# A change to a kernel

A Trainium2 kernel in raw Bass. Each change is traced through the code before it is run; then its result is given, and at the end why.

## The inputs

From the reference program:

~~~python
D_MODEL = 1024
BATCH = 1
SEQ = 1024
DEPTH = 2
DEC_BATCH = 1
DEC_SEQ = 32
PAST_LEN = 256
CHUNK = 64
N_AB_LAYERS = (DEPTH + 1) // 2
N_C_LAYERS = DEPTH // 2
A_WIDTH = D_MODEL // 2
B_WIDTH = D_MODEL // 2
B_GROUPS = 8
B_HEAD_DIM = B_WIDTH // B_GROUPS
GMLP_CHUNK = 128
CONV_A_WIDTH = 31
C_WIDTH = D_MODEL
CONV_C_WIDTH = 3
D_FF = 2816
CONV_F_WIDTH = 3
EPS = 1e-6
kernel_name = "hybrid_streaming_conv_gmlp_encoder_step"
_drawn_inputs = setup_inputs
def setup_inputs(seed: int = 0) -> dict:
    key = jax.random.key(seed)
    ks = jax.random.split(key, 24)
    nrm = jax.random.normal
    f32 = jnp.float32
    d = D_MODEL
    return {
        "x_prompt": nrm(ks[0], (BATCH, SEQ, d), f32),
        "x_sample": nrm(ks[1], (DEC_BATCH, DEC_SEQ, d), f32),
        "state_conv_a": 0.5 * nrm(ks[2], (N_AB_LAYERS, DEC_BATCH, CONV_A_WIDTH - 1, A_WIDTH), f32),
        "state_conv_c": nrm(ks[3], (N_C_LAYERS, DEC_BATCH, CONV_C_WIDTH - 1, C_WIDTH), f32),
        "state_ffn": nrm(ks[4], (DEPTH, DEC_BATCH, CONV_F_WIDTH - 1, D_FF), f32),
        "norm_mix": 1.0 + 0.05 * nrm(ks[5], (DEPTH, d), f32),
        "norm_ffn": 1.0 + 0.05 * nrm(ks[6], (DEPTH, d), f32),
        "norm_final": 1.0 + 0.05 * nrm(ks[7], (d,), f32),
        "w_in_ab": nrm(ks[8], (N_AB_LAYERS, d, 2 * A_WIDTH + 2 * B_WIDTH), f32) * d ** -0.5,
        "conv_a_w": nrm(ks[9], (N_AB_LAYERS, CONV_A_WIDTH, A_WIDTH), f32) * CONV_A_WIDTH ** -0.5,
        "conv_a_b": 0.02 * nrm(ks[10], (N_AB_LAYERS, A_WIDTH), f32),
        "ln_a_g": 1.0 + 0.05 * nrm(ks[11], (N_AB_LAYERS, A_WIDTH), f32),
        "ln_a_b": 0.02 * nrm(ks[12], (N_AB_LAYERS, A_WIDTH), f32),
        "ln_v_g": 1.0 + 0.05 * nrm(ks[13], (N_AB_LAYERS, B_WIDTH), f32),
        "ln_v_b": 0.02 * nrm(ks[14], (N_AB_LAYERS, B_WIDTH), f32),
        "ws_b": nrm(ks[15], (N_AB_LAYERS, B_GROUPS, GMLP_CHUNK, GMLP_CHUNK), f32) * GMLP_CHUNK ** -0.5,
        "bs_b": 1.0 + 0.05 * nrm(ks[16], (N_AB_LAYERS, B_GROUPS, GMLP_CHUNK), f32),
        "w_out_ab": nrm(ks[17], (N_AB_LAYERS, A_WIDTH + B_WIDTH, d), f32) * (A_WIDTH + B_WIDTH) ** -0.5,
        "w_in_c": nrm(ks[18], (N_C_LAYERS, d, 3 * C_WIDTH), f32) * d ** -0.5,
        "conv_c_w": nrm(ks[19], (N_C_LAYERS, CONV_C_WIDTH, C_WIDTH), f32) * CONV_C_WIDTH ** -0.5,
        "w_out_c": nrm(ks[20], (N_C_LAYERS, C_WIDTH, d), f32) * C_WIDTH ** -0.5,
        "w_up": nrm(ks[21], (DEPTH, d, 2 * D_FF), f32) * d ** -0.5,
        "conv_f_w": nrm(ks[22], (DEPTH, CONV_F_WIDTH, D_FF), f32) * CONV_F_WIDTH ** -0.5,
        "w_down": nrm(ks[23], (DEPTH, D_FF, d), f32) * D_FF ** -0.5,
    }
def setup_inputs(seed=0):
    import zlib
    import numpy as np
    out = dict(_drawn_inputs(seed))
    spreads = {}
    factors = {'conv_a_b': 2.819, 'ln_a_b': 5.895, 'ln_v_b': 3.01}
    for name, (base, spread) in spreads.items():
        noise = np.random.default_rng([zlib.crc32(name.encode()), seed]).standard_normal(out[name].shape)
        drawn = base * np.exp(spread * noise) if base else spread * noise
        out[name] = __import__('jax').numpy.asarray(drawn.astype(out[name].dtype))
    for name, factor in factors.items():
        out[name] = (out[name] * factor).astype(out[name].dtype)
    return out
~~~

## The kernel

This version passes the check below. Parts that the changes do not touch are left out, as marked.

~~~python
import numpy as np
import concourse.bass as bass
from concourse import mybir
from contextlib import ExitStack
F32 = mybir.dt.float32
F32R = mybir.dt.float32r
ALU = mybir.AluOpType
ACT = mybir.ActivationFunctionType
P = 128
D = 1024
SEQ = 1024
DEC = 32
# ... lines 13 to 16 left out
KD = D // P
SAMPLE = SEQ
COLS = SEQ + DEC
CUTS = (0, 352, 704, COLS)
CH = CUTS[1]
REST = COLS - CUTS[2]
GAP = 2
GAP_COLS = COLS + GAP
ROW_TILES = 9
# ... lines 26 to 54 left out
FINAL_ROWS = [[(CUTS[c] + 88 * t, 88) for t in range(4)] for c in range(3)]
# ... lines 56 to 71 left out
ROW_REST = COLS - 8 * P
# ... lines 73 to 116 left out
    after = []
# ... lines 118 to 143 left out
    at, after = DONE0[2], []
# ... lines 145 to 157 left out
def evacuated(job):
    return job + 1 if job < JOB_V[0] else job - 7
# ... lines 160 to 167 left out
def build(nc, x_in, slabs, consts_in, mix_in, bs_in, lnv_in, y_out, a_state, c_state, f_state, v_out):
    with ExitStack() as ctx:
# ... lines 170 to 188 left out
        r_rows, _ = place("r_rows", COLS)
        sumsq = r_rows
# ... lines 191 to 213 left out
        bn = ab_small(tail_hi, ROW_TILES * 6)
        mv = ab_small(tail_hi, ROW_TILES * 2)
        var_eps = ab_small(tail_hi, ROW_TILES)
        rstd = ab_small(tail_hi, ROW_TILES)
        neg_mean = ab_small(tail_hi, ROW_TILES)
# ... lines 219 to 225 left out
        psum = ctx.enter_context(nc.psum_tensor("psum", [P, 8, 512], F32))
# ... lines 227 to 238 left out
        def chunk(c):
            return slice(CUTS[c], CUTS[c + 1])
# ... lines 241 to 261 left out
        tmp = [work[:, i * COLS:(i + 1) * COLS] for i in range(2)]
# ... lines 263 to 267 left out
        v_rows = x[:, 0:ROW_TILES * AW].rearrange("p (t f) -> p t f", t=ROW_TILES)
        at = ROW_TILES * AW
# ... lines 270 to 280 left out
        def xs(buf, kp, which, cols=HALF):
# ... lines 282 to 322 left out
        tile_done = sem("tile_done")
        tile_evacuated = sem("tile_evacuated")
        xg_hi_ready = sem("xg_hi_ready")
        xg_ready = sem("xg_ready")
        square_ready = sem("square_ready")
# ... lines 328 to 331 left out
        r_spread = sem("r_spread")
        r_ready = sem("r_ready")
# ... lines 334 to 349 left out
        early_sum = sem("early_sum")
# ... lines 351 to 389 left out
        def _(sp):
# ... lines 391 to 411 left out
            sp.wait_ge(xg_ready, KD)
# ... lines 413 to 420 left out
            sp.wait_ge(tile_evacuated, evacuated(JOB_S[3]))
# ... lines 422 to 445 left out
            for c in range(3):
                for first, end in ((0, 2), (2, DVE_Y), (DVE_Y, KD)):
# ... lines 448 to 451 left out
                    cols = chunk(c)
# ... lines 453 to 456 left out
        def _(pe):
# ... lines 458 to 463 left out
            def bank(pset, c):
                return psum[:, 3 * pset + c, 0:CUTS[c + 1] - CUTS[c]]
            def up_part(pset, slab, ks):
                last = None
                for k in ks:
                    for c in range(3):
                        cols = chunk(c)
                        last = split_product(bank(pset, c), tile_at(slab, k), hi_t[:, k, cols], lo_t[:, k, cols],
                                             k == 0, k == KD - 1)
                return last
            def banks_free(job):
                if JOB_V[0] <= job - 2 <= JOB_VT[3]:
                    pe.wait_ge(v_evacuated, job - 2 - JOB_V[0] + 1)
                elif job >= 2:
                    pe.wait_ge(tile_evacuated, evacuated(job - 2))
            def c_banks_free(job):
                pe.wait_ge(tile_evacuated, c_read(job - 2))
            def slab_ready(p, n):
                pe.wait_ge(weights_ready, LAST_STEP[n] + 1)
                return plain_ring(p, n)
            def up_job(p, job, n, pset, fresh=False):
                (banks_free if p == 0 else c_banks_free)(job)
                slab = slab_ready(p, n)
                if not fresh:
                    up_part(pset, slab, range(KD)).then_inc(tile_done, 1)
                else:
                    for k in range(KD):
                        pe.wait_ge(xg_ready, KD * p + k + 1)
                        last = up_part(pset, slab, [k])
                    last.then_inc(tile_done, 1)
            def down_tile(pset, slab, i, k, slot, n_k):
                for c in range(3):
                    cols = chunk(c)
                    last = split_product(bank(pset, c), tile_at(slab, i), ah[slot][:, cols], al[slot][:, cols],
                                         k == 0, k == n_k - 1)
                return last
            def rms_stats(p, out):
                for t in range(ROW_TILES):
                    n = P if t < 8 else ROW_REST
                    last = nc.tensor.matmul(out[0:n, t:t + 1], sumsq[:, t * P:t * P + n], one[:],
                                            start=True, stop=True)
                last.then_inc(stats_ready, 1)
            def rms_spread(p, rest):
                pe.wait_ge(r_col_ready, p + 1)
                for t in range(ROW_TILES):
                    n = P if t < 8 else ROW_REST
                    out = psum[:, 6 + t // 4, (t % 4) * P:(t % 4 + 1) * P] if t < 8 else rest
                    last = nc.tensor.matmul(out, r_col[:, t:t + 1].to_broadcast([P, P]), ident[:, 0:n],
                                            start=True, stop=True)
# ... lines 513 to 528 stand in the diff
                pe.wait_ge(v_evacuated, JOB_V[c] - JOB_V[0] + 1)
                banks_free(job)
                for t in range(8):
                    nc.tensor.transpose(psum[:, s + t // 4, (t % 4) * P:(t % 4 + 1) * P],
                                        tmp[c % 2][:, t * P:(t + 1) * P], ident[:])
                nc.tensor.transpose(psum[0:DEC, s + 2, 0:P], tmp[c % 2][:, SAMPLE:SAMPLE + DEC],
                                    ident[:]).then_inc(tile_done, 1)
            def mix(c):
                job = JOB_S[c]
                s = 3 * (job % 2)
                banks_free(job)
                for h in range(2):
                    g = 2 * c + h
                    rows = slice(64 * h, 64 * h + 64)
                    for n in range(8):
                        nc.tensor.matmul(psum[rows, s + n // 4, (n % 4) * P:(n % 4 + 1) * P],
                                         v_rows[:, n, 64 * g:64 * g + 64], mix_w[:, g, :],
                                         start=True, stop=True)
                    nc.tensor.matmul(psum[rows, s + 2, DEC:DEC + P], ones, mix_w[:, g, :],
                                     start=True, stop=True)
                    nc.tensor.matmul(psum[rows, s + 2, 0:DEC], v_rows[0:DEC, 8, 64 * g:64 * g + 64],
                                     mix_w[0:DEC, g, 0:DEC], start=True, stop=True)
                    last = nc.tensor.matmul(psum[rows, s + 2, DEC + P:2 * DEC + P], ones[0:DEC, :],
                                            mix_w[0:DEC, g, 0:DEC], start=True, stop=True)
                last.then_inc(tile_done, 1)
            def a_rows(t):
                if t == 0:
                    pe.wait_ge(a_conv_done, 8)
                if t >= 2:
                    pe.wait_ge(row_stats, ROW_TILES + t - 1)
                n = P if t < 8 else DEC
                at_col = t * P if t < 8 else AO_SAMPLE
                for c in range(4):
                    last = nc.tensor.transpose(psum[0:n, 6 + t % 2, c * P:(c + 1) * P],
                                               a_out[c][:, at_col:at_col + n], ident[:])
                last.then_inc(a_rows_ready, 1)
            def spread_ln(n, col, job):
                b0 = 3 * ((job - 1) % 2)
                pe.wait_ge(tile_evacuated, evacuated(job - 1))
                if n == 0:
                    pe.wait_ge(neg_mean_ready, 2)
                    pe.wait_ge(row_stats, 2 * ROW_TILES)
                else:
                    pe.wait_ge(ln_copied, 1)
                for t in range(ROW_TILES):
                    k = P if t < 8 else DEC
                    out = psum[:, 6 + t // 4, (t % 4) * P:(t % 4 + 1) * P] if t < 8 else \
                        psum[:, b0, CH + 2:CH + 2 + DEC]
# ... lines 577 to 579 left out
            def a_statistics(m, k):
                step = 4 * m + k
                if ROWS_STEP <= step < ROWS_STEP + ROW_TILES:
# ... lines 583 to 602 left out
            pe.wait_ge(v_ready, ROW_TILES)
# ... lines 604 to 607 left out
            for m in range(KD):
                slab = slab_ready(0, 16 + m // 2)
                banks_free(JOB_DOWN_B + m)
# ... lines 611 to 618 left out
            for m in range(KD):
                slab = slab_ready(0, 20 + m // 2)
                banks_free(JOB_DOWN_A + m)
# ... lines 622 to 640 left out
            def first_pair(p):
# ... lines 642 to 649 left out
                for kp in range(KP):
                    pe.wait_ge(xg_ready, KD * p + 2 * kp + 1)
                    block_product(a11, X_B11, x_bank, kp, kp == 0, False)
                    block_product(a11, X_B12, Y_BANK, kp, kp == 0, False)
                    pe.wait_ge(xg_ready, KD * p + 2 * kp + 2)
# ... lines 655 to 661 left out
                rms_stats(p, psum[:, 7, 0:ROW_TILES])
# ... lines 663 to 669 left out
                rms_spread(p, psum[:, Y_BANK, 300:300 + ROW_REST])
# ... lines 671 to 673 left out
            def pair(p, b, q):
# ... lines 675 to 685 left out
                if second:
                    pe.wait_ge(r_ready, 2 * (p + 1))
# ... lines 688 to 747 left out
            for q in range(2):
                for m in range(KD):
                    job = 12 + 8 * q + m
                    slab = slab_ready(2, SLAB0[2] + 12 + 2 * q + m // 4)
                    c_banks_free(job)
# ... lines 753 to 759 left out
            for m in range(KD):
                slab = slab_ready(2, SLAB0[2] + 28 + m // 2)
                c_banks_free(40 + m)
                if m == 0:
                    for i in range(2):
                        if i == 1:
                            c_banks_free(41)
# ... lines 767 to 782 left out
            def chunk_spread(c):
                if c:
                    pe.wait_ge(r_ready, 8 + c)
                pe.wait_ge(r_col_ready, 5 + c)
                for t, (at, rows) in enumerate(FINAL_ROWS[c]):
                    at -= CUTS[c]
# ... lines 789 to 791 left out
                last.then_inc(r_spread, 1)
            unit = ("down", FF_BLOCKS - 1)
            for c in range(3):
                cols = chunk(c)
                width = CUTS[c + 1] - CUTS[c]
# ... lines 797 to 815 left out
        def _(pool):
# ... lines 817 to 838 left out
            def early_squares(k, p, m, parts=square, cols=slice(0, COLS)):
                pool.wait_ge(square_ready, KD * p + m + 1)
                if m > 1:
                    pool.wait_ge(early_sum, POOL_SUMS * k + m - 1)
                nc.gpsimd.tensor_tensor(sumsq[:, cols], (parts[0] if m == 1 else sumsq)[:, cols],
                                        parts[m][:, cols], ALU.add).then_inc(early_sum, 1)
            def r_of_frames(p):
                pool.wait_ge(mean_sq_ready, p + 1)
                nc.gpsimd.tensor_tensor(r_col[:, 0:ROW_TILES], mean_sq[:, 0:ROW_TILES], minus_half[:, 0:ROW_TILES],
# ... lines 848 to 854 left out
                        if c >= 2:
                            pool.wait_ge(a_conv_done, 2 * (c - 1))
                        a = tap_prod[(POOL_TAPS * c) % 2]
                    else:
                        pool.wait_ge(a_pool_sum, (POOL_TAPS - 1) * c + i - 1)
                        a = pool_sum[c % 2]
                    nc.gpsimd.tensor_tensor(pool_sum[c % 2], a, tap_prod[(POOL_TAPS * c + i) % 2],
                                            ALU.add).then_inc(a_pool_sum, 1)
            def row_rstd(n):
                pool.wait_ge(var_ready, n)
                nc.gpsimd.tensor_tensor(rstd, var_eps, minus_half[:, 0:ROW_TILES], ALU.pow).then_inc(rstd_ready, 1)
            def last_down(p, n0):
                lo(p - 1, n0 + 1)
                early_squares(p, p, 1, t_sq)
                lo(p - 1, n0 + 2)
                early_squares(p, p, 2, t_sq)
                early_squares(p, p, 3, t_sq)
                lo(p - 1, n0 + 3)
            def t4_lo(s, kp):
                pool.wait_ge(t_hi, 3 * (KP * s + kp) + 3)
                nc.gpsimd.tensor_tensor(xs(xs_lo, kp, X_T4), t4[kp], xs(xs_hi, kp, X_T4).bitcast(F32),
                                        ALU.subtract).then_inc(t4_ready, 1)
            def ffn(p):
                s = p // 2
                entry_lo(p, 0, 0, 0, 1, 2, 3)
                if p == 1:
                    pool.wait_ge(stored, 16)
                t4_lo(s, 0)
                t4_lo(s, 1)
                r_of_frames(p)
                entry_lo(p, 0, 1, 0)
                t4_lo(s, 2)
                entry_lo(p, 0, 1, 1)
                t4_lo(s, 3)
                entry_lo(p, 0, 1, *range(2, GROUPS))
                for unit in UNITS[2:]:
                    if unit[0] == "pair":
                        entry_lo(p, unit[1], unit[2], *range(GROUPS))
                    else:
                        for i in range(2):
# ... lines 895 to 900 stand in the diff
            lo(0, 2)
            for slot in range(2, 19):
                lo(0, slot + 1)
                for c, first, end in A_PLAN.get(slot, ()):
                    pool_taps(c, first, end)
                if slot == 10:
                    row_rstd(1)
                if slot == 16 + (ROWS_STEP + ROW_TILES) // 8:
                    row_rstd(2)
            for c in (2, 3):
                pool.wait_ge(ln_copied, 1)
                nc.gpsimd.tensor_tensor(a_out[c], a_out[c], tap_prod[0], ALU.mult).then_inc(a_scaled_pool, 1)
            lo(0, 20)
            last_down(1, 20)
            ffn(1)
            for m in (1, 2, 3):
                early_squares(2, 2, m)
            n0 = SLAB0[2]
            lo(2, n0)
            lo(2, n0 + 1)
            r_of_frames(2)
            for n in range(n0 + 2, n0 + 29):
                lo(2, n)
            last_down(3, n0 + 28)
            ffn(3)
            def chunk_r(c):
                pool.wait_ge(mean_sq_ready, 5 + c)
                n = slice(4 * c, 4 * c + len(FINAL_ROWS[c]))
                nc.gpsimd.tensor_tensor(r_col[:, n], mean_sq[:, n], minus_half[:, n], ALU.pow).then_inc(r_col_ready, 1)
            def chunk_y(c):
                cols = chunk(c)
                pool.wait_ge(r_ready, 9 + c)
                for m in range(DVE_Y, KD):
                    pool.wait_ge(x_scaled, (KD - DVE_Y) * c + m - DVE_Y + 1)
                    nc.gpsimd.tensor_tensor(x_t[:, m, cols], x_t[:, m, cols], r_rows[:, cols],
                                            ALU.mult).then_inc(y_ready_pool, 1)
            for c in range(3):
                cols = chunk(c)
                early_squares(4 + c, 4 + c, 1, end_square, cols)
                early_squares(4 + c, 4 + c, 2, end_square, cols)
# ... lines 941 to 950 left out
        def _(act):
            def split_hi(p, n):
# ... lines 953 to 956 left out
                nc.scalar.activation(w_hi[:, plain_ring(p, n)], raw_at(n), ACT.Copy).then_inc(weights_hi, 1)
            def down_hi(p, b, i):
# ... lines 959 to 962 left out
                nc.scalar.activation(w_hi[:, ring(p, unit, i)], raw_at(n), ACT.Copy).then_inc(weights_hi, 1)
            def entry_hi(p, b, q, *entries):
                unit = ("pair", b, q)
                sums = 4 * ((2 * FF_BLOCKS - 1) * (p // 2) + 2 * b + q - 1)
                for i in entries:
# ... lines 968 to 973 left out
                    nc.scalar.activation(w_hi[:, ring(p, unit, i)], entry(p, b, q, i),
                                         ACT.Copy).then_inc(weights_hi, 1)
# ... lines 976 to 979 left out
                                     scale=cst("gain", p * KD + m)).then_inc(xg_hi_ready, 1)
            def make_xg(p, m, read):
                act.wait_ge(tile_evacuated, read)
                xg_high(p, m)
                nc.scalar.activation(square[m], x_t[:, m, :], ACT.Square).then_inc(square_ready, 1)
            def tap_products(c, first, end):
                for i in range(first, end):
                    if i == 0:
                        act.wait_ge(ab_const_loaded, 16)
                        act.wait_ge(glu_written, 4 * (c + 2))
                    n = POOL_TAPS - 1
                    used = n * c - 1 if i == 0 else n * c if i == 1 else n * c + max(1, i - 2)
                    if used > 0:
                        act.wait_ge(a_pool_sum, used)
                    k = DVE_TAPS + i
                    nc.scalar.activation(tap_prod[(POOL_TAPS * c + i) % 2], a_in[c][:, k:k + AO_COLS], ACT.Identity,
                                         scale=cst("conv_a_w", c * TAPS_A + k)).then_inc(a_tap_product, 1)
            def sample_products(c, first, end):
                if c >= 2:
                    act.wait_ge(a_acc_s, c - 1)
                for k in range(first, end):
                    src = a_in[c][:, AO_SAMPLE + k:AO_SAMPLE + k + DEC]
                    w = cst("conv_a_w", c * TAPS_A + k)
                    out = s_prod[c % 2][:, k * DEC:(k + 1) * DEC]
                    if k == 0:
                        nc.scalar.activation(out, src, ACT.Identity, scale=w,
                                             bias=cst("conv_a_b", c)).then_inc(s_product, 1)
                    else:
                        nc.scalar.activation(out, src, ACT.Identity, scale=w).then_inc(s_product, 1)
            def sigmoid_gate(c):
                act.wait_ge(tile_evacuated, evacuated(JOB_A[c] + 1))
                nc.scalar.activation(tmp[1], tmp[1], ACT.Sigmoid).then_inc(sigmoid_done, 1)
            def first_squares(*tiles):
                for m in tiles:
                    nc.scalar.activation(square[m], x_t[:, m, :], ACT.Square).then_inc(square_ready, 1)
            act.wait_ge(consts_made, 3)
            nc.scalar.activation(var_eps, ones[:, 0:ROW_TILES], ACT.Copy).then_inc(var_eps_set, 1)
            hi(0)
            act.wait_ge(gains_loaded, 16)
# ... lines 1019 to 1033 stand in the diff
                if c == 0:
                    act.wait_ge(glu_written, 16)
                if c >= 2:
                    act.wait_ge(tile_done, JOB_VT[c - 2] + 1)
                b = 3 * (job % 2)
                nc.scalar.activation(tmp[c % 2][:, 0:CUTS[2]].rearrange("p (c n) -> p c n", c=2),
                                     psum[:, b:b + 2, 0:CH], ACT.Copy)
                nc.scalar.activation(tmp[c % 2][:, chunk(2)], psum[:, b + 2, 0:REST],
                                     ACT.Copy).then_inc(v_evacuated, 1)
            def v_rows_out_of_psum(c):
                job = JOB_VT[c]
                s = 3 * (job % 2)
                act.wait_ge(tile_done, job + 1)
                nc.scalar.activation(v_rows[:, 0:8, c * P:(c + 1) * P],
                                     psum[:, s:s + 2, :].rearrange("p a (b f) -> p (a b) f", f=P), ACT.Copy)
                nc.scalar.activation(v_rows[0:DEC, 8, c * P:(c + 1) * P], psum[0:DEC, s + 2, 0:P],
                                     ACT.Copy).then_inc(v_evacuated, 1)
            def v_norm():
                act.wait_ge(neg_mean_ready, 1)
                for t in reversed(range(ROW_TILES)):
                    n = P if t < 8 else DEC
                    nc.scalar.activation(v_rows[0:n, t, :], v_rows[0:n, t, :], ACT.Identity,
                                         scale=rstd[0:n, t:t + 1],
                                         bias=neg_mean[0:n, t:t + 1]).then_inc(v_ready, 1)
            def b_hi(c):
                act.wait_ge(tile_evacuated, evacuated(JOB_S[c] + 1))
                nc.scalar.activation(ah[c], tmp[0], ACT.Copy).then_inc(act_hi_ready, 1)
            for slot in range(2, 19):
                if slot in (7, 8, 9, 10):
                    v_out_of_psum(slot - 7)
                if slot == 10:
                    v_rows_out_of_psum(2)
                hi(slot + 1)
                if slot in (2, 4, 6):
                    sigmoid_gate(slot // 2 - 1)
                if slot in (8, 9):
                    v_rows_out_of_psum(slot - 8)
                if slot == 10:
                    v_rows_out_of_psum(3)
                if slot == 12:
# ... lines 1074 to 1082 left out
            def ln_out_of_psum(n, b0):
                dst = tap_prod[n]
                act.wait_ge(ln_spread, n + 1)
                nc.scalar.activation(dst[:, 0:SEQ], psum[:, 6:8, :].rearrange("p a b -> p (a b)"), ACT.Copy)
                nc.scalar.activation(dst[:, AO_SAMPLE:AO_SAMPLE + DEC], psum[:, b0, CH + 2:CH + 2 + DEC],
                                     ACT.Copy).then_inc(ln_copied, 1)
# ... lines 1089 to 1097 left out
            for c in range(4):
# ... lines 1099 to 1105 left out
                nc.scalar.activation(ah[c][:, 0:SEQ], a_out[c][:, 0:SEQ], ACT.Copy)
                nc.scalar.activation(ah[c][:, SAMPLE:SAMPLE + DEC], a_out[c][:, AO_SAMPLE:AO_SAMPLE + DEC],
                                     ACT.Copy).then_inc(act_hi_ready, 1)
            def last_down(p, n0, read):
                for m in range(KD):
# ... lines 1111 to 1115 left out
                    if m > 4:
                        act.wait_ge(early_sum, POOL_SUMS * p + m - 4)
# ... lines 1118 to 1131 left out
            def t_high(p, kp):
                made = 4 * (KP * (p // 2) + kp)
                for i, (at, t) in enumerate(((X_T2, t2), (X_T3, t3), (X_T4, t4))):
                    act.wait_ge(t_made, made + 2 + i)
                    nc.scalar.activation(xs(xs_hi, kp, at), t[kp], ACT.Copy).then_inc(t_hi, 1)
            def first_pair(p):
# ... lines 1138 to 1147 left out
                nc.scalar.activation(two(g[:, 2:2 + HALF]), halves_of(X_BANKS[0]), ACT.Copy).then_inc(part_copied, 1)
                at = 2 + HALF
                nc.scalar.activation(g[:, at:at + PART], psum[:, Y_BANK, 0:PART], ACT.Copy)
                nc.scalar.activation(g[:, at + PART:2 + SEQ], psum[:, Y_BANK + 1, 0:split],
                                     ACT.Copy).then_inc(part_copied, 1)
                nc.scalar.activation(g[:, 2 + SAMPLE + GAP:2 + GAP_COLS], psum[:, Y_BANK + 1, split:PART],
                                     ACT.Copy).then_inc(part_copied, 1)
# ... lines 1155 to 1158 left out
            def t1_high(p):
                act.wait_ge(tile_done, group_done(p, 0, 0, FIRST_DONE))
                for kp in range(KP):
                    nc.scalar.activation(xs(xs_hi, kp, X_T1), t1[kp], ACT.Copy).then_inc(t1_hi, 1)
            def hidden_hi(p, b, q):
# ... lines 1164 to 1170 left out
                nc.scalar.activation(ah[slot], prod[q], ACT.Copy).then_inc(act_hi_ready, 1)
# ... lines 1172 to 1178 left out
            def pair(p, at):
# ... lines 1180 to 1196 left out
                nc.scalar.activation(two(half(prod[q], 1)), halves_of(x_bank), ACT.Copy).then_inc(part_copied, 1)
# ... lines 1198 to 1204 left out
                nc.scalar.activation(two(half(prod[q], 0)), halves_of(x_bank), ACT.Copy).then_inc(part_copied, 1)
# ... lines 1206 to 1208 left out
                nc.scalar.activation(two(half(prod[q], 1)), halves_of(Z_BANK), ACT.Copy).then_inc(part_copied, 1)
# ... lines 1210 to 1235 left out
            last_down(1, 20, lambda m: evacuated(JOB_DOWN_A + m))
# ... lines 1237 to 1243 left out
            def c_hidden_hi(c):
                a = ACT0[2] + c
                act.wait_ge(product_done, a - ACT0[1] + 1)
                nc.scalar.activation(ah[c % 4], c_prod[c % 2], ACT.Copy).then_inc(act_hi_ready, 1)
# ... lines 1248 to 1259 left out
            for c in range(3):
                cols = chunk(c)
# ... lines 1262 to 1270 left out
        def _(dve):
            def wide_banks(pset):
                return psum[:, 3 * pset:3 * pset + 2, 0:CH]
            def rest_bank(pset, at=0, end=REST):
                return psum[:, 3 * pset + 2, at:end]
            def wide(ap):
                return ap[:, 0:CUTS[2]].rearrange("p (c n) -> p c n", c=2)
            def times_r(done, pset, out):
                dve.wait_ge(tile_done, done)
                dve.tensor_tensor(wide(out), wide_banks(pset), wide(r_rows), ALU.mult)
                dve.tensor_tensor(out[:, chunk(2)], rest_bank(pset), r_rows[:, chunk(2)],
                                  ALU.mult).then_inc(tile_evacuated, 1)
            def late_squares(k, p, m, parts=square, cols=slice(0, COLS)):
# ... lines 1284 to 1289 left out
                if m == KD - 1:
                    dve.wait_ge(squares_summed, n + 3)
                    dve.wait_ge(early_sum, POOL_SUMS * (k + 1))
                    dve.tensor_tensor(sumsq[:, cols], sumsq[:, cols], part, ALU.add).then_inc(squares_summed, 1)
            def xg_low(p, m):
                dve.wait_ge(xg_hi_ready, KD * p + m + 1)
                dve.scalar_tensor_tensor(lo_t[:, m, :], x_t[:, m, :], cst("gain", p * KD + m),
                                         hi_t[:, m, :].bitcast(F32), ALU.mult,
                                         ALU.subtract).then_inc(xg_ready, 1)
            def add_down(done, before, pset, m, loaded=None):
# ... lines 1300 to 1304 left out
                dve.tensor_tensor(x_t[:, m, chunk(2)], rest_bank(pset), x_t[:, m, chunk(2)],
                                  ALU.add).then_inc(tile_evacuated, 1)
            def ab_add(job, m):
                add_down(job + 1, evacuated(job - 1), job % 2, m, loaded=32)
            def c_add(job, m):
                add_down(c_done(job), c_read(job - 1), job % 2, m)
            def ff_add(p, b, m):
                add_down(down_done(p, b, m), down_read(p, b, m) - 1, m % 2, m)
            def mean_square(p, sums):
                dve.wait_ge(stats_ready, p + 1)
                dve.tensor_scalar(mean_sq[:, 0:8], sums[:, 0:8], 1.0 / D, EPS, ALU.mult, ALU.add)
                dve.tensor_scalar(mean_sq[0:ROW_REST, 8:9], sums[0:ROW_REST, 8:9], 1.0 / D, EPS, ALU.mult,
                                  ALU.add).then_inc(mean_sq_ready, 1)
            def copy_r(p, rest):
                dve.wait_ge(r_spread, p + 1)
                dve.tensor_copy(r_rows[:, 0:1024], psum[:, 6:8, :].rearrange("p a b -> p (a b)")).then_inc(r_ready, 1)
                dve.tensor_copy(r_rows[:, 1024:COLS], rest).then_inc(r_ready, 1)
                dve.wait_ge(r_ready, 2 * (p + 1))
            def rms(p):
                mean_square(p, psum[:, 0, CH + 2:CH + 2 + ROW_TILES])
                copy_r(p, psum[:, 0, CH + 30:CH + 30 + ROW_REST])
            def conv_start(t, par, w_at, w_name, state_at, state_name, new, new_at):
                g = conv_in[par]
                last_frames = g[:, 992:GAP_COLS + 2].rearrange("p (a b) -> p a b", b=34)[:, :, 32:34]
                dve.tensor_scalar(new[:, new_at:new_at + 4].rearrange("p (a b) -> p a b", a=2), last_frames,
                                  1.0, None, ALU.mult).then_inc(state_saved, 1)
                dve.tensor_scalar(g[:, 2 + SEQ:2 + SEQ + GAP], cst(state_name, state_at, 2), 1.0, None,
                                  ALU.mult).then_inc(history_set, 1)
                dve.wait_ge(history_set, t + 1)
                dve.tensor_scalar(conv_out[par], g[:, 0:GAP_COLS], cst(w_name, w_at), None,
                                  ALU.mult).then_inc(conv_tap, 1)
            def conv_more(t, par, w_at, w_name, k):
                dve.wait_ge(conv_tap, t * 3 + k)
                dve.scalar_tensor_tensor(conv_out[par], conv_in[par][:, k:k + GAP_COLS], cst(w_name, w_at + k),
                                         conv_out[par], ALU.mult, ALU.add).then_inc(conv_tap, 1)
            def low(out, src, high):
                return dve.tensor_tensor(out, src, high.bitcast(F32), ALU.subtract)
            dve.wait_ge(gains_loaded, 16)
            dve.memset(mean_sq[:], 1.0)
            dve.memset(mv, 0.0).then_inc(pad_cleared, 1)
            for m in range(KD):
                xg_low(0, m)
            for m in range(5, KD):
                late_squares(0, 0, m)
            dve.wait_ge(squares_summed, DVE_SUMS)
# ... lines 1350 to 1356 stand in the diff
                if k < DVE_TAPS:
                    w = cst("conv_a_w", c * TAPS_A + k)
                    src = a_in[c][:, k:k + SEQ]
                if k == 0:
                    dve.wait_ge(glu_written, 4 * (c + 2))
                    if c:
                        dve.wait_ge(a_conv_done, 2 * c)
                    b = cst("conv_a_b", c)
                    dve.tensor_scalar(conv_acc, src, w, b, ALU.mult, ALU.add).then_inc(a_tap, 1)
                elif k < DVE_TAPS:
                    dve.wait_ge(a_tap, DVE_TAPS * c + k)
                    dve.scalar_tensor_tensor(conv_acc, src, w, conv_acc, ALU.mult, ALU.add).then_inc(a_tap, 1)
                else:
                    dve.wait_ge(s_product, DVE_TAPS * (c + 1))
                    dve.tensor_reduce(conv_s, s_prod[c % 2].rearrange("p (k n) -> p n k", k=DVE_TAPS),
                                      mybir.AxisListType.X, ALU.add).then_inc(a_acc_s, 1)
                    dve.wait_ge(a_tap, DVE_TAPS * (c + 1))
                    dve.wait_ge(a_acc_s, c + 1)
                    dve.wait_ge(a_pool_sum, (POOL_TAPS - 1) * (c + 1))
                    part = pool_sum[c % 2]
                    dve.tensor_tensor(a_out[c][:, 0:SEQ], conv_acc, part[:, 0:SEQ], ALU.add).then_inc(a_conv_done, 1)
                    dve.tensor_tensor(a_out[c][:, AO_SAMPLE:AO_SAMPLE + DEC], conv_s,
                                      part[:, AO_SAMPLE:AO_SAMPLE + DEC], ALU.add).then_inc(a_conv_done, 1)
            def taps(first, end):
                for step in range(first, end):
                    tap(step // (DVE_TAPS + 1), step % (DVE_TAPS + 1))
            def glu(c):
                a = a_in[c]
                dve.wait_ge(sigmoid_done, c + 1)
                dve.tensor_tensor(a[:, HA:HA + SEQ], tmp[0][:, 0:SEQ], tmp[1][:, 0:SEQ],
                                  ALU.mult).then_inc(glu_written, 1)
                dve.tensor_tensor(a[:, A_COLS - DEC:A_COLS], tmp[0][:, SAMPLE:SAMPLE + DEC],
                                  tmp[1][:, SAMPLE:SAMPLE + DEC], ALU.mult).then_inc(glu_written, 1)
                if c == 0:
                    dve.wait_ge(ab_const_loaded, 16)
                dve.tensor_copy(a[:, HA + SEQ:HA + SEQ + HA], cst("state_a", c * HA, HA)).then_inc(glu_written, 1)
                dve.wait_ge(glu_written, 4 + 4 * c + 3)
                last_frames = a[:, 992:A_COLS].rearrange("p (a b) -> p a b", b=62)[:, :, 32:62]
                dve.tensor_copy(new_a[:, c * 2 * HA:(c + 1) * 2 * HA].rearrange("p (a b) -> p a b", a=2),
                                last_frames).then_inc(glu_written, 1)
# ... lines 1397 to 1405 left out
                                         ALU.mult).then_inc(neg_mean_ready, 1)
            def v_statistics():
                dve.wait_ge(v_evacuated, 8)
                dve.wait_ge(var_eps_set, 1)
                for t in range(ROW_TILES):
                    row_moment(t, t, v_rows[0:P if t < 8 else DEC, t, :])
                dve.wait_ge(row_moments, ROW_TILES)
                dve.scalar_tensor_tensor(var_eps[:, 0:8], mean_sq[:, 0:8], EPS, mv_t[:, 0:8, 1], ALU.mult, ALU.add)
                dve.scalar_tensor_tensor(var_eps[0:DEC, 8:9], mean_sq[0:DEC, 8:9], EPS, mv_t[0:DEC, 8:9, 1],
                                         ALU.mult, ALU.add).then_inc(var_ready, 1)
            def v_sample():
                dve.wait_ge(v_ready, ROW_TILES)
                dve.wait_ge(mix_loaded, 48)
                dve.tensor_tensor(lnv_g, lnv_g, v_rows[0:DEC, 8, :], ALU.mult).then_inc(v_sample_ready, 1)
                dve.wait_ge(v_sample_ready, 1)
                dve.tensor_tensor(lnv_g, lnv_g, lnv_b, ALU.add).then_inc(v_sample_ready, 1)
            def mixed(c):
                s = 3 * (JOB_S[c] % 2)
                g, b = cst("ln_v_g", c), cst("ln_v_b", c)
                dve.wait_ge(tile_done, JOB_S[c] + 1)
                dve.scalar_tensor_tensor(mix_bias[:, 0:P], psum[:, s + 2, DEC:DEC + P], b, mix_b[:, c, :],
                                         ALU.mult, ALU.add).then_inc(mix_bias_ready, 1)
                dve.scalar_tensor_tensor(mix_bias[:, P:P + DEC], psum[:, s + 2, DEC + P:2 * DEC + P], b,
                                         mix_b[:, c, 0:DEC], ALU.mult, ALU.add).then_inc(mix_bias_ready, 1)
                dve.wait_ge(mix_bias_ready, 2 * (c + 1))
                dve.scalar_tensor_tensor(tmp[1][:, 0:SEQ].rearrange("p (n i) -> p n i", i=P),
                                         psum[:, s:s + 2, :].rearrange("p a (b i) -> p (a b) i", i=P), g,
                                         mix_bias[:, 0:P].rearrange("p (a i) -> p a i", a=1).to_broadcast([P, 8, P]),
                                         ALU.mult, ALU.add)
                dve.scalar_tensor_tensor(tmp[1][:, SAMPLE:SAMPLE + DEC], psum[:, s + 2, 0:DEC], g,
                                         mix_bias[:, P:P + DEC], ALU.mult, ALU.add).then_inc(tile_evacuated, 1)
                dve.wait_ge(tile_evacuated, evacuated(JOB_S[c]))
                dve.tensor_tensor(tmp[1], tmp[1], r_rows[:], ALU.mult).then_inc(mix_times_r, 1)
            def gated_b(c):
                job = JOB_S[c] + 1
                dve.wait_ge(tile_done, job + 1)
                dve.wait_ge(mix_times_r, c + 1)
                dve.tensor_tensor(wide(tmp[0]), wide_banks(job % 2), wide(tmp[1]), ALU.mult)
                dve.tensor_tensor(tmp[0][:, chunk(2)], rest_bank(job % 2), tmp[1][:, chunk(2)],
                                  ALU.mult).then_inc(tile_evacuated, 1)
# ... lines 1446 to 1452 stand in the diff
            ab_times_r(2, tmp[0])
            taps(3, 9)
            ab_times_r(3, tmp[1])
            taps(9, 11)
            glu(1)
            taps(11, 14)
            ab_times_r(4, tmp[0])
            taps(14, 20)
            ab_times_r(5, tmp[1])
            taps(20, 22)
            glu(2)
            dve.wait_ge(mix_loaded, 48)
            dve.memset(mix_w[64:P, :, 0:64], 0.0).then_inc(mask_set, 1)
            taps(22, 51)
            v_statistics()
            taps(51, 53)
            neg_mean_rstd(1)
            ab_times_r(14, tmp[0])
            taps(53, 58)
            v_sample()
            ab_times_r(15, tmp[1])
            taps(58, 60)
            glu(3)
            for c in range(4):
                step = 60 + 6 * c
                mixed(c)
                taps(step, step + 5)
                gated_b(c)
                if c < 3:
                    taps(step + 5, step + 6)
                b_low(c)
            taps(83, 84)
            ab_add(JOB_DOWN_B, 0)
            taps(84, 4 * (DVE_TAPS + 1))
            ab_add(JOB_DOWN_B + 1, 1)
            for t in range(ROW_TILES):
                dve.wait_ge(a_rows_ready, t + 1)
                row_moment(ROW_TILES + t, t, psum[0:P if t < 8 else DEC, 6 + t % 2, :])
                m = (ROWS_STEP + t) // 4
                if (ROWS_STEP + t) % 4 == 3:
                    ab_add(JOB_DOWN_B + m, m)
            dve.wait_ge(row_moments, 2 * ROW_TILES)
# ... lines 1495 to 1544 left out
            def normed_low(p, m):
                dve.wait_ge(xg_hi_ready, KD * p + m + 1)
                dve.scalar_tensor_tensor(normed_tile(xs_lo, m), x_t[:, m, :], cst("gain", p * KD + m),
                                         normed_tile(xs_hi, m).bitcast(F32), ALU.mult,
                                         ALU.subtract).then_inc(xg_ready, 1)
# ... lines 1550 to 1589 left out
            def first_pair(p):
# ... lines 1591 to 1599 left out
                mean_square(p, psum[:, 7, 0:ROW_TILES])
                sums(p, 0, 1, 2)
                combine(p, 3)
                copy_r(p, psum[:, Y_BANK, 300:300 + ROW_REST])
                dve.wait_ge(part_copied, 3 * n + 3)
                dve.tensor_tensor(g[:, 2:2 + SEQ], g[:, 2:2 + SEQ], r_rows[:, 0:SEQ], ALU.mult).then_inc(tile_evacuated, 1)
                sample = g[:, 2 + SAMPLE + GAP:2 + GAP_COLS]
                dve.tensor_tensor(sample, sample, r_rows[:, SAMPLE:COLS], ALU.mult).then_inc(tile_evacuated, 1)
# ... lines 1608 to 1615 left out
                for i, bank in enumerate((Z_BANK, X_BANKS[0])):
                    dve.tensor_tensor(two(half(prod[0], i)), halves_of(bank), two(half(r_rows[:], i)),
# ... lines 1618 to 1620 left out
            def gate_second_half(p, b, q):
# ... lines 1622 to 1626 left out
                dve.tensor_tensor(g[:, at:at + PART], psum[:, x_bank, 0:PART], r_rows[:, HALF:HALF + PART], ALU.mult)
                dve.tensor_tensor(g[:, at + PART:2 + SEQ], psum[:, x_bank + 1, 0:split],
                                  r_rows[:, HALF + PART:SEQ], ALU.mult)
                dve.tensor_tensor(g[:, 2 + SAMPLE + GAP:2 + GAP_COLS], psum[:, x_bank + 1, split:PART],
                                  r_rows[:, SAMPLE:COLS], ALU.mult).then_inc(tile_evacuated, 1)
# ... lines 1632 to 1644 left out
            def pair(p, at):
# ... lines 1646 to 1670 left out
                dve.tensor_tensor(g0, g0, r_rows[:, 0:HALF], ALU.mult).then_inc(gate_scaled, 1)
# ... lines 1672 to 1681 left out
                dve.tensor_tensor(prod[q], prod[q], r_rows[:], ALU.mult).then_inc(up_scaled, 1)
# ... lines 1683 to 1729 left out
            rms(2)
# ... lines 1731 to 1770 left out
            def chunk_add(c, m):
                cols = chunk(c)
# ... lines 1773 to 1775 left out
                dve.tensor_tensor(x_t[:, m, cols], psum[:, n % 6, 0:CUTS[c + 1] - CUTS[c]], x_t[:, m, cols],
# ... lines 1777 to 1783 left out
            def chunk_r(c):
                dve.wait_ge(r_spread, 5 + c)
                dve.tensor_copy(r_rows[:, chunk(c)], psum[:, 6, 0:CUTS[c + 1] - CUTS[c]]).then_inc(r_ready, 1)
                dve.wait_ge(r_ready, 9 + c)
            def chunk_y(c, first, end):
                cols = chunk(c)
                for m in range(first, end):
                    dve.scalar_tensor_tensor(x_t[:, m, cols], x_t[:, m, cols], cst("gain", 4 * KD + m),
                                             r_rows[:, cols], ALU.mult, ALU.mult).then_inc(y_ready, 1)
            def chunk_squares(c, m):
                late_squares(4 + c, 4 + c, m, end_square, chunk(c))
# ... lines 1795 to 1905 left out
~~~

## The check

Each version is built for the chip and then run in the instruction-level simulator with its race detector on. The run must end, and the outputs must be finite and agree with the reference within bounds. A version can fail by a data race, a semaphore race, a deadlock, NaN or inf, wrong values, a read of memory that it has not written, or a refusal by the build. The simulator fills memory that was never written with NaN and refuses most reads of bytes that still belong to an earlier tile.

## Change 1, to the kernel above

~~~diff
--- before.py
+++ after.py
@@ -513,16 +513,22 @@
                 last.then_inc(r_spread, 1)
             def phase_start(p):
                 slab = SLAB0[p]
-                early, late = (4, 6) if p == 0 else (0, 5)
                 up_job(p, 0, slab, 0, fresh=True)
-                (banks_free if p == 0 else c_banks_free)(1)
+                if p:
+                    c_banks_free(1)
                 ring1 = slab_ready(p, slab + 1)
-                up_part(1, ring1, range(0, early))
+                if p == 0:
+                    up_part(1, ring1, range(0, 5))
+                    pe.wait_ge(tile_evacuated, evacuated(0))
                 pe.wait_ge(squares_summed, DVE_SUMS * (p + 1))
                 rms_stats(p, psum[:, 0, CH + 2:CH + 2 + ROW_TILES])
-                up_part(1, ring1, range(early, late))
-                rms_spread(p, psum[:, 0, CH + 30:CH + 30 + ROW_REST])
-                up_part(1, ring1, range(late, KD)).then_inc(tile_done, 1)
+                if p == 0:
+                    up_part(1, ring1, range(5, KD)).then_inc(tile_done, 1)
+                    rms_spread(p, psum[:, 3, CH + 30:CH + 30 + ROW_REST])
+                else:
+                    up_part(1, ring1, range(0, 5))
+                    rms_spread(p, psum[:, 0, CH + 30:CH + 30 + ROW_REST])
+                    up_part(1, ring1, range(5, KD)).then_inc(tile_done, 1)
             def turn_v(c):
                 job = JOB_VT[c]
                 s = 3 * (job % 2)
@@ -895,6 +901,7 @@
                             split_lo_halves(step_of(p, unit, i), ring(p, unit, i), raw_at(slab_of(p, unit, i)))
             lo(0, 0)
             lo(0, 1)
+            pool.wait_ge(xg_ready, KD)
             for m in (1, 2, 3):
                 early_squares(0, 0, m)
             r_of_frames(0)
@@ -1019,15 +1026,19 @@
             for m in range(KD):
                 act.wait_ge(x_loaded[m], 16)
                 xg_high(0, m)
-                if m == 0:
-                    first_squares(0)
-                if m == 2:
-                    first_squares(1)
+                if m == KD - 2:
                     hi(1)
-                if m == 3:
-                    first_squares(2)
-            first_squares(*range(3, KD))
+            first_squares(*range(KD))
+            act.wait_ge(tile_done, 1)
+            act.wait_ge(early_sum, 1)
+            nc.scalar.activation(tmp[0][:, 0:CUTS[2]].rearrange("p (c n) -> p c n", c=2), psum[:, 0:2, 0:CH], ACT.Copy)
+            nc.scalar.activation(tmp[0][:, chunk(2)], psum[:, 2, 0:REST], ACT.Copy).then_inc(tile_evacuated, 1)
             hi(2)
+            act.wait_ge(r_spread, 1)
+            nc.scalar.activation(r_rows[:, 0:1024], psum[:, 6:8, :].rearrange("p a b -> p (a b)"),
+                                 ACT.Copy).then_inc(r_ready, 1)
+            nc.scalar.activation(r_rows[:, 1024:COLS], psum[:, 3, CH + 30:CH + 30 + ROW_REST],
+                                 ACT.Copy).then_inc(r_ready, 1)
             def v_out_of_psum(c):
                 job = JOB_V[c]
                 act.wait_ge(tile_done, job + 1)
@@ -1350,7 +1361,7 @@
             for c in range(4):
                 dve.memset(a_in[c][:, 0:HA], 0.0).then_inc(glu_written, 1)
             dve.wait_ge(pad_cleared, 1)
-            rms(0)
+            mean_square(0, psum[:, 0, CH + 2:CH + 2 + ROW_TILES])
             def ab_times_r(job, out):
                 times_r(job + 1, job % 2, out)
             def tap(c, k):
@@ -1446,7 +1457,9 @@
             def b_low(c):
                 dve.wait_ge(act_hi_ready, c + 1)
                 low(al[c], tmp[0], ah[c]).then_inc(act_ready, 1)
-            ab_times_r(0, tmp[0])
+            dve.wait_ge(r_ready, 2)
+            dve.wait_ge(tile_evacuated, evacuated(0))
+            dve.tensor_tensor(tmp[0], tmp[0], r_rows[:], ALU.mult)
             ab_times_r(1, tmp[1])
             glu(0)
             taps(0, 3)
~~~

### Trace

1. Hunks in diff order.
 - PE `phase_start`: the k split of job 1 changes. For p = 0 there is a new wait on `tile_evacuated` before the stats in bank 0, and the spread's remainder moves from bank 0 to bank 3, after `tile_done`.
 - Pool: a new wait `xg_ready >= KD` before the first early squares.
 - ACT: the order of squares and `hi(1)` changes. New copies go from banks 0-2 to `tmp[0]` (incrementing `tile_evacuated`), and from banks 6, 7, 3 to `r_rows` (incrementing `r_ready` twice).
 - DVE: `rms(0)` shrinks to `mean_square(0)`, dropping `copy_r(0)`.
 - DVE: `ab_times_r(0, tmp[0])` becomes two waits and an SBUF multiply in place.

2. The PE for p = 0. The removed `banks_free(1)` tests `JOB_V[0] <= -1` and `job >= 2`. Job 1 meets neither, so no wait is lost. Job 0 fills banks 0, 1, 2 and sets `tile_done` 1. Job 1 accumulates k = 0..4 in banks 3, 4, 5, then PE waits for `evacuated(0)` = 1. `rms_stats` writes bank 0, columns 354..362. Job 1 finishes k = 5..7, giving `tile_done` 2. Every k appears once, with k = 0 as start and k = 7 as stop.

3. For p = 2 the old values were early 0, late 5. `up_part(1, ring1, range(0, 0))` issued nothing. The new branch issues stats, k 0..4, spread into bank 0, k 5..7, which is the same sequence. `rms(2)` still reads the remainder at bank 0, columns 382..413, so reader and writer agree.

4. Does the spread in bank 3 hurt job 1? The remainder has `ROW_REST` = 1056 - 1024 = 32 columns, at 382..413, outside job 1's 0..351 and below 512. The Trainium skill's PSUM page says a first matmul clears the written-bits of the whole bank but not the data. Job 1's last accumulation was issued earlier and PE matmuls complete in order, so no partial sum remains to be overwritten.

5. Could DVE read bank 3 for job 1 while the spread writes it, since `tile_done` 2 comes before the spread? `ab_times_r(1, tmp[1])` stands after `dve.wait_ge(r_ready, 2)`. Those two increments come from ACT copies issued after `r_spread` 1, and the second is the copy out of bank 3 itself. Both the PE write and the ACT read of bank 3 are therefore complete before DVE enters. The bank conflict is closed.

6. Bank 0: ACT reads banks 0-2 after `tile_done` 1, while PE works in banks 3-5. The stats writes wait for `tile_evacuated` 1, which is carried by the second ACT copy. ACT is FIFO, so the first copy is done too. DVE reads the stats after `stats_ready` 1. Job 2 rewrites bank 0 only after `rms_spread`, which waited for `r_col_ready` 1, itself after `mean_sq_ready` 1, carried by the last stats read. Closed.

7. Job 2 now finds `tile_evacuated` 1 already met. Formerly that count also covered the copy of the remainder out of bank 0, but the remainder now lies in bank 3. Job 3, which writes bank 3, waits for `evacuated(1)` = 2, from DVE after `r_ready` 2. PE next writes banks 6 and 7 in `a_rows`, after `a_conv_done` 8, a DVE count beyond `r_ready` 2.

8. Who else owns `tmp[0]`, a part of `work`? The layout of `square` is left out. ACT waits `early_sum` 1, meaning Pool has finished reading `square[0]` and `square[1]`. If `square[0]` lies under `tmp[0]`, this is exactly the needed wait. A later square there, or DVE's partial sum from `late_squares`, would not be covered by it, but no printed line places one there. ACT's own write of `square[0]` precedes the Pool sum through `square_ready`.

9. `sumsq` and `r_rows` are the same bytes. Pool's last write is `early_sum` 3, DVE's final sum waits on it, and PE reads after `squares_summed` reaches `DVE_SUMS`. ACT writes after `r_spread` 1, issued on PE behind the stats matmuls. The chain Pool, DVE, PE, ACT is complete. Row r is written whole: 0..1023 from banks 6-7 and 1024..1055 from bank 3.

10. Semaphores with two incrementing engines. `tile_evacuated`: ACT makes 1, and DVE waits for 1 before `ab_times_r(1)` makes 2. `r_ready`: ACT makes 1 and 2, DVE waits for 2, and any later `copy_r` starts from there with 2(p + 1) unchanged. No wait can be met by the wrong increment. The total per semaphore is as before, since `times_r` gave one for job 0 and `copy_r(0)` gave two.

11. Is the in-place product in `tmp[0]` visible to `glu(0)` without its own increment? DVE waits `r_ready` 2 and `evacuated(0)`, multiplies, then runs `ab_times_r(1)`, whose last instruction makes `tile_evacuated` 2. DVE is FIFO, so the earlier multiply has completed by then. `sigmoid_gate(0)` waits for the count of `JOB_A[0] + 1`, and `glu(0)` waits for `sigmoid_done` 1. With job 0 and 1 as the first pair, the chain passes through count 2.

12. Deadlock. ACT: `hi(0)`, eight `xg_high` with `hi(1)` at m = 6, eight squares, `tile_done` 1. That count needs `lo(0,0)` and `xg_ready` 1..8, neither behind the new ACT waits. Pool: `lo(0,1)` needs `hi(1)`, already issued; then `xg_ready` 8; then `square_ready` 2, 3, 4. ACT gets `early_sum` 1 and copies. PE passes to stats, DVE to `mean_sq_ready`, Pool to `r_col_ready`, PE to `r_spread`, ACT to `r_ready` 2. `hi(2)` now stands in front of the r copies. Its internal waits are left out. It stood after the squares before as well, and PE reaches both `tile_done` 1 and 2 without anything behind it. If it waits for slab 0's slot, `tile_done` 1 suffices. No visible cycle.

13. Operands. ACT reads `psum[:, 0:2, 0:CH]` as [128, 2, 352] into `tmp[0][:, 0:704]`, then [128, 352] into the rest. The r copy is [128, 1024], then [128, 32]. All are PSUM reads on ACT with SBUF writes, legal by the skill's PSUM page. The DVE multiply has [128, 1056] on all three operands. Values: (psum) times r equals the former fused product.

14. Regrouping the squares: `square_ready` still counts m in order 0..7, and `first_squares` had no buffer wait for m = 3..7 before either. `x_t` is not overwritten meanwhile on a printed line: ACT's writes of `v_rows`, which lies in `x`, and the down additions come later.

15. Weighing: bank 3 and the two shared semaphores close through `r_ready` 2 and `evacuated(0)`. The riskiest new access is ACT's early write of `tmp[0]` over a square buffer, closed by `act.wait_ge(early_sum, 1)` as far as the printed lines show. The forecast is that the version passes, with the residual risk in the hidden buffer layout and in `hi(2)`.

Verdict before the run: it passes the check (chance of passing: 87 in 100).

### Result

The version passed the check. It also gave the right result on a Trainium2 chip.

## Why change 1 passed

A near version failed with a data race:

~~~text
RaceCondition: Single-core race (core 0)
WRITE(work_58) without proper synchronization with prior op READ(work_58) which is Pool instruction #13, but this WRITE is only synchronized with Pool instructions through #11.
Prior Instruction I-16557 :  PL TensorTensor wait:S[square_ready]>=2 out=[dt.float32@r_rows_57_set:[[1056, 128], [1, 1056]]] in=[dt.float32@work_58_set:[[4230, 128], [1, 1056]], dt.float32@work_58_set+1056:[[4230, 128], [1, 1056]]] op=AluOpType.add  update:S[early_sum]++1
[cut]
~~~

From that version to this one:

~~~diff
--- before.py
+++ after.py
@@ -1031,4 +1031,5 @@
             first_squares(*range(KD))
             act.wait_ge(tile_done, 1)
+            act.wait_ge(early_sum, 1)
             nc.scalar.activation(tmp[0][:, 0:CUTS[2]].rearrange("p (c n) -> p c n", c=2), psum[:, 0:2, 0:CH], ACT.Copy)
             nc.scalar.activation(tmp[0][:, chunk(2)], psum[:, 2, 0:REST], ACT.Copy).then_inc(tile_evacuated, 1)
~~~

The place most open to a break is ACT's early copy of job 0 into `tmp[0]`. In the kernel before the change, `ab_times_r(0, tmp[0])` was the writer, on DVE after `late_squares` had waited for `early_sum` at `POOL_SUMS * (k + 1)`, so Pool's sums were complete.

ACT now writes much earlier. The near version waited only on `act.wait_ge(tile_done, 1)`. Its message names a Pool TensorTensor that waits for `square_ready` 2 and reads `work_58` at offsets 0 and 1056, each 1056 long. `tmp[0]` is `work[:, 0:COLS]`, so the first operand, `square[0]`, is the same bytes. The writes were synchronized with Pool only through #11, while the reader is #13: a finished matmul job says nothing about that sum.

The passing version adds `act.wait_ge(early_sum, 1)`, the count that this very instruction raises. The message gives the bytes and the missing order. The rule, that a writer must wait for the reader's completion, rests on the skill's statement that engines synchronize only through semaphores.

Taking the copies of r off DVE holds too: `dve.wait_ge(r_ready, 2)` puts the product, and job 1's read of bank 3, after ACT's last copy.

The trace in hindsight. Step 8 decided it: it made the overlap of `square[0]` with `tmp[0]` a condition and named `early_sum` 1 as the wait for it. Step 8 rested on the left-out layout of `square`; the near message supplies it, offsets 0 and 1056 of `work_58`, and also confirms step 9's point that `sumsq` and `r_rows` share bytes. Step 9 took three Pool sums, with `POOL_SUMS` not printed. Step 12 left the inner waits of `hi(2)` open; the passing run and the chip run show no hang there.

To carry over. When a buffer's first write moves to another engine and earlier in time, find every reader of the old contents and check that the new writer waits on a count which that reader raises, or which a later compute instruction or drain of that reader's engine raises (as in step 6), or on one that follows it through a chain of waits as in step 9; a matmul's completion does not cover a Pool sum that PE had not waited behind.
